# A change to a kernel

A Trainium2 kernel in raw Bass. Each change is traced through the code before it is run; then its result is given, and at the end why.

## The inputs

From the reference program:

~~~python
D_MODEL = 1024
BATCH = 1
SEQ = 256
DEPTH = 2
GLA_HEADS = 4
GLA_DK = 64
GLA_DV = 128
GLA_KEY = GLA_HEADS * GLA_DK
GLA_VAL = GLA_HEADS * GLA_DV
GATE_RANK = 16
GATE_NORMALIZER = 16.0
CHUNK = 64
CONV_CH = 512
CONV_WIDTH = 31
MIX_WIDTH = GLA_VAL + CONV_CH
IN_COLS = 2 * GLA_KEY + 2 * GLA_VAL + GATE_RANK + 2 * CONV_CH
D_FF = 2816
N_EXPERTS = 8
TOP_K = 2
N_DENSE = (DEPTH + 1) // 2
N_MOE = DEPTH // 2
EPS = 1e-6
kernel_name = "hybrid_gla_conformer_moe_trunk"
_drawn_inputs = setup_inputs
def setup_inputs(seed: int = 0) -> dict:
    key = jax.random.key(seed)
    ks = jax.random.split(key, 24)
    f32 = jnp.float32
    nrm = lambda k, s, sc: jax.random.normal(k, s, f32) * sc
    D = D_MODEL
    return {
        "x": jax.random.normal(ks[0], (BATCH, SEQ, D), f32),
        "ln1_w": 1.0 + nrm(ks[1], (DEPTH, D), 0.02),
        "w_in": nrm(ks[2], (DEPTH, D, IN_COLS), D ** -0.5),
        "w_gate_up": nrm(ks[3], (DEPTH, GATE_RANK, GLA_KEY), GATE_RANK ** -0.5),
        "b_gate": nrm(ks[4], (DEPTH, GLA_KEY), 0.1),
        "gla_norm_w": 1.0 + nrm(ks[5], (DEPTH, GLA_DV), 0.02),
        "conv_w": nrm(ks[6], (DEPTH, CONV_WIDTH, CONV_CH), CONV_WIDTH ** -0.5),
        "conv_b": nrm(ks[7], (DEPTH, CONV_CH), 0.02),
        "cn_w": 1.0 + nrm(ks[8], (DEPTH, CONV_CH), 0.02),
        "cn_b": nrm(ks[9], (DEPTH, CONV_CH), 0.02),
        "w_out": nrm(ks[10], (DEPTH, MIX_WIDTH, D), MIX_WIDTH ** -0.5),
        "ln2_w": 1.0 + nrm(ks[11], (DEPTH, D), 0.02),
        "wd_gate": nrm(ks[12], (N_DENSE, D, D_FF), D ** -0.5),
        "wd_up": nrm(ks[13], (N_DENSE, D, D_FF), D ** -0.5),
        "wd_down": nrm(ks[14], (N_DENSE, D_FF, D), D_FF ** -0.5),
        "w_router": nrm(ks[15], (N_MOE, D, N_EXPERTS), D ** -0.5),
        "we_gate": nrm(ks[16], (N_MOE, N_EXPERTS, D, D_FF), D ** -0.5),
        "we_up": nrm(ks[17], (N_MOE, N_EXPERTS, D, D_FF), D ** -0.5),
        "we_down": nrm(ks[18], (N_MOE, N_EXPERTS, D_FF, D), D_FF ** -0.5),
        "final_norm_w": 1.0 + nrm(ks[19], (D,), 0.02),
    }
def setup_inputs(seed=0):
    import zlib
    import numpy as np
    out = dict(_drawn_inputs(seed))
    spreads = {}
    factors = {}
    for name, (base, spread) in spreads.items():
        noise = np.random.default_rng([zlib.crc32(name.encode()), seed]).standard_normal(out[name].shape)
        drawn = base * np.exp(spread * noise) if base else spread * noise
        out[name] = __import__('jax').numpy.asarray(drawn.astype(out[name].dtype))
    for name, factor in factors.items():
        out[name] = (out[name] * factor).astype(out[name].dtype)
    return out
~~~

## The kernel

This version passes the check below. Parts that the changes do not touch are left out, as marked.

~~~python
from contextlib import ExitStack
import concourse.bass as bass
from concourse import mybir
F32 = mybir.dt.float32
F32R = mybir.dt.float32r
I32 = mybir.dt.int32
U8 = mybir.dt.uint8
ALU = mybir.AluOpType
ACT = mybir.ActivationFunctionType
AX = mybir.AxisListType.X
P = 128
UNIT = 2048
# ... lines 13 to 17 left out
def trunk(nc, x, ln1_w, w_in, w_gate_up, b_gate, gla_norm_w, conv_w, conv_b, cn_w, cn_b, w_out,
          ln2_w, wd_gate, wd_up, wd_down, w_router, we_gate, we_up, we_down, final_norm_w, out):
    _, T, D = x.shape
    L, _, IN_COLS = w_in.shape
    RANK, KEY = w_gate_up.shape[1:]
    DV = gla_norm_w.shape[1]
    TAPS, CH = conv_w.shape[1:]
    VAL = w_out.shape[1] - CH
    HEADS = VAL // DV
    DK = KEY // HEADS
    FF = wd_gate.shape[2]
    NE = w_router.shape[2]
    TT, KD, CT, KT = T // P, D // P, CH // P, KEY // P
    HALF = D // 2
    assert (T, D, DK, DV, KEY, L) == (256, 1024, 64, P, 256, 2) and FF % 512 == 256 and NE == 8
# ... lines 33 to 49 left out
    def used(n):
        for l in range(L):
# ... lines 52 to 75 left out
    APART = 16
    QS = APART // 4
    ON_PE = [[1, 2, 3], [1, 2, 3]]
    ctx = ExitStack()
    with ctx:
        def sem(name):
            return ctx.enter_context(nc.semaphore(name))
        def on(stack):
            return lambda name, shape, dt=F32: stack.enter_context(nc.sbuf_tensor(name, shape, dt))
        sb = on(ctx)
# ... lines 86 to 88 left out
        w_lo = [sb(f"w_lo{i}", [P, UNIT], F32R) for i in range(RAW)]
        w_hi = sb("w_hi", [P, RING, UNIT], F32R)
        X = sb("X", [P, TT, D])
        s_t = ExitStack()
        t_mem = on(s_t)("t_mem", [P, 2, KD * T])
        s_t.close()
        t_hi = sb("t_hi", [P, KD, T], F32R)
        t_lo = sb("t_lo", [P, KD, T], F32R)
        lnw = sb("lnw", [P, D])
        ident = sb("ident", [P, P])
        ones = sb("ones", [P, P])
        masks = sb("masks", [P, 8, P], U8)
        taps = sb("taps", [P, L, TAPS, 2])
        ident4 = sb("ident4", [P, 32])
        NPV = KT + 3 * CT + 1
        pv = sb("pv", [P, L, NPV])
        s_gr = ExitStack()
        gr_mem = on(s_gr)("gr_mem", [P, L, 2 * KD * RANK])
        s_gr.close()
        gr_both = sb("gr_both", [P, L, KD, 2, RANK], F32R)
        gr_hi, gr_lo = gr_both[:, :, :, 0, :], gr_both[:, :, :, 1, :]
        wgu = sb("wgu", [2 * RANK, L, KEY])
        rt = sb("rt", [P, KD, NE])
        eps = sb("eps", [P, 1])
        ss = sb("ss", [P, TT])
        rstd = sb("rstd", [P, TT])
        slot_of = sb("slot_of", [P, ITEMS + 1, TT])
        gate_of = sb("gate_of", [P, ITEMS + 1, TT])
        dest_of = sb("dest_of", [P, NE, TT])
# ... lines 118 to 124 stand in the diff
        tap_rows = sc("tap_rows", [P, P])
        pv_rows = sc("pv_rows", [P, P])
        gr_raw = sc("gr_raw", [P, L, KD, RANK])
        rt_raw = sc("rt_raw", [P, KD, NE])
        shift_rows = sc("shift_rows", [P, L, P])
        sc("beside_cu", [P, 2880 - L * P])
        mask_f = sc("mask_f", [P, 8, P])
        s0.close()
        s1 = ExitStack()
        h = on(s1)("h", [P, TT, D])
        s1.close()
        s2 = ExitStack()
        sm = on(s2)
        qk = sm("qk", [P, 2, KT, T])
        o_sq = qk[:].rearrange("p a k t -> p (a k t)")
        qkE = [sm("qkE", [P, 2, KT, T])[:], lnw[:].rearrange("p (a k t) -> p a k t", a=2, k=KT)]
        og = qkE[0].rearrange("p a k t -> p (a k t)")
        Difs = sm("Difs", [P, 2, KT, T])
        cum = sm("cum", [P, KT, T])
        att = sm("att", [P, 2, 2 * TT, P])
        attx = sm("attx", [P, 2, 2, P])
        v = sm("v", [P, TT, VAL])
        PAD = TAPS - 1
        cu = sm("cu", [P, 2, PAD + T])
        acc = sm("acc", [P, CT, T])
        acc_odd = sm("acc_odd", [P, T])
        shifted = sm("shifted", [P, 12, T + APART - 4])
        shift_w = sm("shift_w", [P, QS, 4, 2, 32])
        c_sq = shifted[:].rearrange("p c t -> p (c t)")[:, 0:CT * T]
        c_rms = cum[:, 0, :]
        gr_t = Difs[0:2 * RANK, 1, 0, :]
        cgate = acc[:, 2:4, :]
        o_ss = sm("o_ss", [P, TT * HEADS])
        acc_sum = shifted[:].rearrange("p c t -> p (c t)")[:, CT * T:(CT + 2) * T].rearrange("p (g t) -> p g t", g=2)
        xT = [Difs[:].rearrange("p a k t -> p (a k t)"), att[:].rearrange("p r a i -> p (r a i)")]
        s2.close()
        s3 = ExitStack()
        sd = on(s3)
        dg = sd("dg", [P, 512])
        dact = sd("dact", [P, 512])
        dT_hi = sd("dT_hi", [P, 2, 2, T], F32R)
        dT_lo = sd("dT_lo", [P, 2, 2, T], F32R)
# ... lines 167 to 188 left out
        before = se("before", [P, P])
# ... lines 190 to 193 left out
        YB = ctx.enter_context(nc.psum_tensor("YB", [P, 4, 512], F32))
# ... lines 195 to 199 left out
        first_lnw_ready, first_lnw_turned, first_lnw_columns, first_lnw_spread = (sem(s) for s in (
            "first_lnw_ready", "first_lnw_turned", "first_lnw_columns", "first_lnw_spread"))
        rows_ready, lnw_ready = sem("rows_ready"), sem("lnw_ready")
        gr_ready, small_ready = sem("gr_ready"), sem("small_ready")
        hi_ready, lo_ready, unit_used = sem("hi_ready"), sem("lo_ready"), sem("unit_used")
        first_half_hi, first_half_lo = sem("first_half_hi"), sem("first_half_lo")
        pool_step, consts_ready, turned_rows, params_ready = sem("pool_step"), sem("consts_ready"), sem("turned_rows"), sem("params_ready")
        small_hi, small_lo, router_ready = sem("small_hi"), sem("small_lo"), sem("router_ready")
        squared, rooted, inverted, normed = sem("squared"), sem("rooted"), sem("inverted"), sem("normed")
        h_turned, t_hi_ready, t_lo_ready = sem("h_turned"), sem("t_hi_ready"), sem("t_lo_ready")
        tile_done = sem("tile_done")
        first_half_raw = sem("first_half_raw")
        added = sem("added")
# ... lines 213 to 218 stand in the diff
        conv_step = [sem(f"conv_step{c}") for c in range(2)]
        ident4_ready, shift_w_ready, conv_placed, conv_added, acc_summed = (sem(s) for s in (
            "ident4_ready", "shift_w_ready", "conv_placed", "conv_added", "acc_summed"))
        gate_abs, gate_exp, gate_ln, gate_min, gate_sub, cum_ready = (sem(s) for s in ("gate_abs", "gate_exp", "gate_ln", "gate_min", "gate_sub", "cum_ready"))
        qk_ready, v_ready = sem("qk_ready"), sem("v_ready")
        dif_ready, decay_ready, qkE_ready, level_done, level_read = (sem(s) for s in (
            "dif_ready", "decay_ready", "qkE_ready", "level_done", "level_read"))
        coarse_read = sem("coarse_read")
        o_done, o_squared, o_summed, o_rooted, o_inverted, og_ready, o_gated, o_turned, mix_hi, mix_lo = (sem(s) for s in (
            "o_done", "o_squared", "o_summed", "o_rooted", "o_inverted", "og_ready", "o_gated", "o_turned", "mix_hi", "mix_lo"))
        c_summed, c_centred, c_squared, c_varied, c_rooted, c_inverted, c_scaled, c_silu, c_hi, c_lo = (sem(s) for s in (
            "c_summed", "c_centred", "c_squared", "c_varied", "c_rooted", "c_inverted", "c_scaled", "c_silu", "c_hi", "c_lo"))
        dgate_ready, dact_ready, dT_hi_ready, dT_lo_ready = (sem(s) for s in ("dgate_ready", "dact_ready", "dT_hi_ready", "dT_lo_ready"))
# ... lines 232 to 258 left out
        DVE_CONV = [[(w % 2 if ON_PE[l][0] == 1 else c, c, w) for w in range(TAPS) for c in range(ON_PE[l][0])] for l in range(L)]
        PE_CONV = [[(i, c, h_, q) for i, c in enumerate(ON_PE[l]) for h_ in range(2) for q in range(QS)] for l in range(L)]
        GROUPS_BEFORE = [0, len(ON_PE[0]), len(ON_PE[0]) + len(ON_PE[1])]
        STEPS_BEFORE = [[sum(len([1 for a, _, _ in DVE_CONV[k] if a == chain]) for k in range(l)) for l in range(L + 1)] for chain in range(2)]
# ... lines 263 to 276 left out
        taps_x = gr_mem[:, 0, 0:L * QS * 24].rearrange("p (l q b) -> p l q b", l=L, q=QS)
        def conv_operand(i):
            if i == 0:
                return shift_w[:]
            return t_mem[:, i - 1, HEADS * T:(HEADS + CT) * T].rearrange("p (q b v j) -> p q b v j", q=QS, b=4, v=2)
# ... lines 282 to 289 left out
        def _(sp):
            def small(l):
                sp.dma_start(tap_rows[2 * TAPS * l:2 * TAPS * (l + 1), :], conv_w[l, :, 0:2 * P].rearrange("w (c p) -> w c p", p=P)).then_inc(rows_ready, 16)
                for src, at0, k in ((b_gate, PV_BG, KT), (conv_b, PV_CB, CT), (cn_w, PV_CW, CT), (cn_b, PV_CBB, CT), (gla_norm_w, PV_GN, 1)):
                    r = l * NPV + at0
                    sp.dma_start(pv_rows[r:r + k, :], src[l].rearrange("(c p) -> c p", p=P)).then_inc(rows_ready, 16)
# ... lines 296 to 307 left out
            def load_mixer(l):
                for j, name in enumerate(ORDER[l]):
                    c0 = IN_AT[name]
                    load(BASE[l] + j, w_in[l, :, c0:c0 + 256].rearrange("(k p) c -> p k c", p=P), 8)
                    if l == 0 and j == 0:
                        for layer in range(L):
                            sp.dma_start(gr_raw[:, layer], w_in[layer, :, OFF_R:OFF_R + RANK].rearrange("(k p) c -> p k c", p=P)).then_inc(gr_ready, 16)
                    if l == 0 and j == 1:
                        for layer in range(L):
                            small(layer)
                        sp.dma_start(pv_rows[L * NPV:L * NPV + KD, :], ln2_w[1].rearrange("(k p) -> k p", p=P)).then_inc(rows_ready, 16)
# ... lines 319 to 362 left out
                sp.dma_start(out[0, P * t:P * (t + 1), :], h[:, t, :]).then_inc(out_stored, 16)
            sp.wait_ge(out_stored, 16 * TT)
        norm_weights = [ln1_w[0], ln2_w[0], ln1_w[1], ln2_w[1], final_norm_w]
        @block.gpsimd
        def _(pool):
            steps = [0]
            def step(ins):
                steps[0] += 1
                ins.then_inc(pool_step, 1)
                pool.wait_ge(pool_step, steps[0])
            step(pool.memset(ident[:], 0.0))
            step(pool.affine_select(out=ident[:], in_=ident[:], compare_op=ALU.not_equal, fill=1.0, base=0,
                                    pattern=[[-1, P]], channel_multiplier=1))
            step(pool.memset(eps[:], EPS))
            step(pool.memset(ones[:], 1.0))
            step(pool.memset(shift_rows[:], 0.0))
            for l in range(L):
                for q in range(QS):
                    for ahead in range(2):
                        w0 = APART - 1 + 4 * q - APART * ahead
                        first = max(0, -w0)
                        r0 = 24 * q + ahead
                        pool.dma_start(shift_rows[r0:r0 + 23:2, l, 32 * first:P].rearrange("p (s c) -> p s c", c=32),
                                       conv_w[l, w0 + first:w0 + 4, P:CH].rearrange("s (b c) -> b s c", c=32)).then_inc(shift_rows_ready, 16)
            step(pool.memset(mask_f[:], 0.0))
            for n, s in enumerate(LEVELS[1:]):
                if s:
                    m = mask_f[:, n, :].rearrange("p (b s) -> p b s", s=2 * s)[:, :, s:2 * s]
                    nb = P // (2 * s)
                    step(pool.memset(m, 1.0))
                    step(pool.affine_select(out=m, in_=m, compare_op=ALU.is_ge, fill=0.0, base=0,
# ... lines 394 to 396 left out
                else:
                    step(pool.tensor_copy(mask_f[:, n, :], ident[:]))
# ... lines 399 to 404 left out
            for l in range(L):
# ... lines 406 to 479 left out
        def _(act):
# ... lines 481 to 493 left out
            def preload(func):
                act.activation(idle[:, len(preloads):len(preloads) + 1], eps[:], func)
# ... lines 496 to 514 left out
            def mixer(l):
# ... lines 516 to 573 left out
                def place(i):
                    act.wait_ge(conv_grouped, GROUPS_BEFORE[l] + i + 1)
                    c = ON_PE[l][i]
                    for h_ in range(2):
                        for j in range(2):
                            rows = slice(64 * h_ + 32 * j, 64 * h_ + 32 * (j + 1))
                            act.activation(acc[rows, c, :], conv_bank(l, i)[64 * j:64 * j + 32, T * h_:T * (h_ + 1)], ACT.Identity,
                                           bias=pv[rows, l, PV_CB + c:PV_CB + c + 1]).then_inc(conv_placed, 1)
# ... lines 582 to 601 left out
                if l == 0:
# ... lines 603 to 620 left out
                    coarse(2)
                    hi(b + 11)
                    preload(ACT.Sigmoid)
                    conv_gate(1)
                    preload(ACT.Exp)
                    decays(5)
                    hi(b + 12)
                    decays(6)
                    hi(b + 13)
                    decays(7)
                    preload(ACT.Silu)
                    gates()
                    place(0)
# ... lines 634 to 641 stand in the diff
                    preload(ACT.Sigmoid)
                    conv_gate(0)
                    preload(ACT.Exp)
                    decays(0)
                    decays(1)
                    hi(b + 7)
                    q_k()
                    v_half(0)
                    decays(2)
                    hi(b + 8)
                    v_half(1)
                    coarse(0)
                    hi(b + 9)
# ... lines 655 to 658 left out
                    coarse(2)
                    hi(b + 11)
                    preload(ACT.Sigmoid)
                    conv_gate(1)
                    preload(ACT.Exp)
                    decays(5)
                    hi(b + 12)
                    decays(6)
                    hi(b + 13)
                    decays(7)
                    preload(ACT.Silu)
                    gates()
                    place(0)
# ... lines 672 to 679 stand in the diff
                for t in range(TT):
                    act.wait_ge(c_centred, TT * l + t + 1)
                    act.activation(by_tile[t], acc[:, :, P * t:P * (t + 1)], ACT.Square).then_inc(c_squared, 1)
                for t in range(TT):
                    tok = slice(P * t, P * (t + 1))
                    act.wait_ge(c_varied, TT * l + t + 1)
                    act.activation(c_rms[:, tok], WB[SQUARE_BANK[t]][:, 0:P], ACT.Sqrt, scale=1.0 / CH, bias=eps[:]).then_inc(c_rooted, 1)
                preload(ACT.Silu)
                for t in range(TT):
                    act.wait_ge(c_scaled, TT * l + t + 1)
                    for c in range(CT):
                        act.activation(by_tile[t][:, c, :], acc[:, c, P * t:P * (t + 1)], ACT.Silu,
                                       scale=pv[:, l, PV_CW + c:PV_CW + c + 1], bias=pv[:, l, PV_CBB + c:PV_CBB + c + 1]).then_inc(c_silu, 1)
# ... lines 693 to 695 left out
            act.dma_start(lnw[0:KD, 0:P], ln1_w[0].rearrange("(k p) -> k p", p=P)).then_inc(first_lnw_ready, 16)
# ... lines 697 to 708 left out
            act.wait_ge(gr_ready, 16 * L)
            for l in range(L):
# ... lines 711 to 820 left out
        def _(dve):
# ... lines 822 to 855 left out
                dve.tensor_tensor(X[:, t, :], X[:, t, :], YB[:, 2 * t:2 * t + 2, :].rearrange("p a c -> p (a c)"),
                                  ALU.add).then_inc(added, 1)
            def seam(j, n, behind_first=None):
                dve.wait_ge(tile_done, j)
                residual(0)
                if behind_first is not None:
                    behind_first()
                normalize(j, 0)
                turned(j, 0)
                after_unit(n)
                residual(1)
                normalize(j, 1)
# ... lines 868 to 876 stand in the diff
                    after_unit(number_of(l, "G1"))
                shape = [P, QS, 8, 32]
                some = taps_x[:, l, :, 8 * (ON_PE[l][i] - 1):8 * ON_PE[l][i]]
                dve.tensor_tensor(conv_operand(i).rearrange("p q b v j -> p q (b v) j"),
                                  ident4[:].unsqueeze(1).unsqueeze(1).broadcast_to(shape),
                                  some.unsqueeze(3).broadcast_to(shape), ALU.mult).then_inc(shift_w_ready, 1)
            def mixer(l):
                b = BASE[l]
                def conv_input(g):
                    dve.wait_ge(cgate_ready, 2 * l + g + 1)
                    dve.wait_ge(pads_ready, 3 * (l + 1) + 1)
                    dve.tensor_tensor(acc[:, 2:4, :] if g else cu[:, :, PAD:], cgate, in_bank(f"CA{g}").rearrange("p (c t) -> p c t", c=2),
                                      ALU.mult).then_inc(cu_ready, 1)
                def add_ahead(i):
                    c = ON_PE[l][i]
                    for h_ in range(2):
                        for j in range(2):
                            dve.wait_ge(conv_placed, 4 * (GROUPS_BEFORE[l] + i) + 2 * h_ + j + 1)
                            rows = slice(64 * h_ + 32 * j, 64 * h_ + 32 * (j + 1))
                            part = acc[rows, c, APART:T]
                            dve.tensor_tensor(part, part, conv_bank(l, i)[64 * j + 32:64 * j + 64, T * h_:T * (h_ + 1) - APART],
                                              ALU.add).then_inc(conv_added, 1)
                def sum_groups(g):
# ... lines 900 to 902 left out
                    if g == 0:
                        for chain in range(2):
                            dve.wait_ge(conv_step[chain], STEPS_BEFORE[chain][l + 1])
                        if ON_PE[l][0] == 1:
                            dve.tensor_tensor(acc[:, 0, :], acc[:, 0, :], acc_odd[:], ALU.add).then_inc(odd_added, 1)
# ... lines 908 to 911 left out
                def conv(count):
                    for chain, c, w in DVE_CONV[l][done[0]:done[0] + count]:
                        dst = acc_odd[:] if chain != c else acc[:, c, :]
                        before_it = len([1 for a, _, k in DVE_CONV[l] if a == chain and k < w])
                        if w == 0:
                            dve.wait_ge(cu_ready, 2 * l + c // 2 + 1)
                            dve.tensor_scalar(dst, cu[:, c, 0:T], taps[:, l, 0, c:c + 1],
                                              pv[:, l, PV_CB + c:PV_CB + c + 1], ALU.mult, ALU.add).then_inc(conv_step[chain], 1)
                        elif before_it == 0:
                            dve.tensor_scalar(dst, cu[:, c, w:w + T], taps[:, l, w, c:c + 1], None, ALU.mult).then_inc(conv_step[chain], 1)
                        else:
                            dve.wait_ge(conv_step[chain], STEPS_BEFORE[chain][l] + before_it)
                            dve.scalar_tensor_tensor(out=dst, in0=cu[:, c, w:w + T], scalar=taps[:, l, w, c:c + 1],
                                                     in1=dst, op0=ALU.mult, op1=ALU.add).then_inc(conv_step[chain], 1)
                    done[0] += count
# ... lines 927 to 976 left out
                def level_read_out(n):
                    dve.wait_ge(level_done, 9 * l + n + 1)
                    if n == COARSE:
                        dve.wait_ge(coarse_read, COARSE_READS[-1] * (l + 1))
                    else:
                        dve.wait_ge(level_read, FINE * l + n - COARSE)
                    bank, s = 2 * (n % 2), LEVELS[n]
                    dst, mask = att[:].rearrange("p r a i -> p (r a) i"), masks[:, n - 1:n, :].broadcast_to([P, 4 * TT, P])
                    src = YB[:, bank:bank + 2, :].rearrange("p r (a i) -> p (r a) i", i=P)
                    if s:
                        dst, mask = (a.rearrange("p q (b w) -> p q b w", w=2 * s)[:, :, :, s:] for a in (dst, mask))
                        src = src[:, :, 0:P // 2].rearrange("p q (b w) -> p q b w", w=s)
                    dve.copy_predicated(dst, mask, src).then_inc(level_read, 1)
# ... lines 990 to 1001 stand in the diff
                    dve.tensor_tensor(rt[:], rt_raw[:], YB[:, 2, ln_at:ln_at + KD].unsqueeze(2).broadcast_to([P, KD, NE]),
                                      ALU.mult).then_inc(router_ready, 1)
                    dve.tensor_copy(pv[:].rearrange("p l c -> p (l c)"),
                                    YB[:, 2, pv_at:pv_at + L * NPV]).then_inc(params_ready, 1)
                if l == 0:
                    dve.wait_ge(router_ready, 1)
                dve.wait_ge(gr_done, l + 1)
                dve.tensor_copy(gr_t, YB[0:2 * RANK, 0, 0:T]).then_inc(gr_copied, 1)
                lo(b + 5 if l else b + 2)
                dve.wait_ge(logit_done, l + 1)
                dve.wait_ge(gate_abs, KT * (l + 1))
                for k in range(KT):
# ... lines 1014 to 1017 left out
                dve.wait_ge(gate_min, l + 1)
                dve.tensor_tensor(cum[:], cum[:], Difs[:, 0], ALU.subtract).then_inc(gate_sub, 1)
                dve.wait_ge(gate_sub, l + 1)
                if l == 0:
                    dve.wait_ge(pool_step, 4)
                for k in range(KT):
                    for t in range(TT):
                        c = cum[:, k, P * t:P * (t + 1)]
                        ins = dve.tensor_tensor_scan(c, ones[:], c, 0.0, ALU.mult, ALU.add)
                ins.then_inc(cum_ready, 1)
                if l == 0:
                    lo(b + 3)
                differences(0)
# ... lines 1031 to 1040 stand in the diff
                    differences(3)
                    lo(b + 7)
                    conv_weights(0, 0)
                    decayed(2)
                    differences(4)
                    lo(b + 8)
                    decayed(3)
                    differences(5)
# ... lines 1049 to 1055 stand in the diff
                    lo(b + 10)
                    decayed(5)
                    level_read_out(4)
                    differences(7)
                    decayed(6)
                    lo(b + 11)
# ... lines 1062 to 1082 stand in the diff
                else:
                    lo(b + 6)
                    conv_input(0)
                    conv(12)
                    decayed(0)
                    decayed(1)
                    differences(2)
                    differences(3)
                    lo(b + 7)
                    decayed(2)
                    differences(4)
                    lo(b + 8)
                    decayed(3)
                    differences(5)
# ... lines 1097 to 1103 stand in the diff
                    lo(b + 10)
                    decayed(5)
                    level_read_out(4)
                    differences(7)
                    decayed(6)
                    lo(b + 11)
# ... lines 1110 to 1128 stand in the diff
                lo_half(b + 12, 0)
                for t in range(TT):
                    tok = slice(P * t, P * (t + 1))
                    dve.wait_ge(c_summed, TT * l + t + 1)
                    dve.scalar_tensor_tensor(out=acc[:, :, tok], in0=WB[SUM_BANK[t]][:, 0:P].unsqueeze(1).broadcast_to([P, CT, P]),
                                             scalar=-1.0 / CH, in1=acc[:, :, tok], op0=ALU.mult, op1=ALU.add).then_inc(c_centred, 1)
                lo_half(b + 12, 1)
                for t in range(TT):
                    tok = slice(P * t, P * (t + 1))
                    dve.wait_ge(c_rooted, TT * l + t + 1)
                    dve.reciprocal(c_rms[:, tok], c_rms[:, tok]).then_inc(c_inverted, 1)
                    dve.wait_ge(c_inverted, TT * l + t + 1)
                    dve.tensor_tensor(acc[:, :, tok], acc[:, :, tok], c_rms[:, tok].unsqueeze(1).broadcast_to([P, CT, P]),
# ... lines 1142 to 1154 left out
            dve.tensor_copy(lnw[:, P:P + KD], YB[:, 1, 0:KD]).then_inc(first_lnw_columns, 1)
# ... lines 1156 to 1164 left out
            dve.wait_ge(small_hi, L)
            for l in range(L):
# ... lines 1167 to 1220 left out
            def step(ins):
                steps[0] += 1
                ins.then_inc(route_step, 1)
                dve.wait_ge(route_step, steps[0])
            chosen, score, first, prefer, sorted_lg, sorted_score, second, comb, place, over, rank = (rout[:, k] for k in range(1, 12))
# ... lines 1226 to 1242 left out
            lg = YB[:, 0, 0:TT * KD * NE].rearrange("p (t e) -> p t e", t=TT)[:, :, 0:NE]
# ... lines 1244 to 1263 left out
            step(dve.tensor_tensor(place, YB[:, 1, 0:TT * NE].rearrange("p (t e) -> p t e", t=TT), chosen, ALU.mult))
            for t in range(TT):
                ins = dve.tensor_scalar(sel[:, t, :], slot_no[:], place[:, t, 0:1], None, ALU.is_equal)
# ... lines 1267 to 1310 left out
            step(dve.tensor_copy(slot_of[:, 0:NE, :].rearrange("p e t -> p t e"), place))
# ... lines 1312 to 1351 left out
            def tables(part):
# ... lines 1353 to 1359 left out
                if part in (1, 2):
                    table, values = (slot_of, place) if part == 1 else (gate_of, comb)
# ... lines 1362 to 1440 left out
        def _(pe):
# ... lines 1442 to 1449 left out
            def channels_unit(n, bank, between=None):
                hi, lo = (w.rearrange("p (k c) -> p k c", k=KD) for w in unit(n))
                for f in range(2):
# ... lines 1453 to 1455 left out
                    for k in range(KD):
# ... lines 1457 to 1459 left out
                        ins = pe.matmul(dst, hi[:, k, cols], t_lo[:, k, :], start=False, stop=(k == KD - 1))
                ins.then_inc(unit_used, 1)
            def narrow(dst, both, j):
                for k in range(KD):
# ... lines 1464 to 1467 left out
                    ins = pe.matmul(dst, small, t_lo[:, k, :], start=False, stop=(k == KD - 1))
                return ins
            def tokens_half(n, bank, t, j=None, within=None):
                if n == 0 and t == 0:
                    hi, lo = w_hi[:, hi_slot(0), :].rearrange("p (k c) -> p k c", k=KD), w_lo[0][:].rearrange("p (k c) -> p k c", k=KD)
                else:
                    hi, lo = (w.rearrange("p (k c) -> p k c", k=KD) for w in unit(n))
                dst = bank[:, 256 * t:256 * (t + 1)]
                for k in range(KD):
# ... lines 1477 to 1488 left out
                    ins = pe.matmul(dst, t_lo[:, k, tok], hi[:, k, :], start=False, stop=(k == KD - 1))
# ... lines 1490 to 1551 left out
            def turn_x(t, halves):
                for g in halves:
# ... lines 1554 to 1557 left out
                    for k in range(4):
                        c0 = P * (4 * g + k)
                        ins = pe.transpose(turn_bank(3, 2 * t + g)[:, P * k:P * (k + 1)], X[:, t, c0:c0 + P], ident[:])
                    ins.then_inc(x_turned, 1)
            def logits(t, g):
# ... lines 1563 to 1565 left out
                for k in range(4 * g, 4 * g + 4):
                    cols = NE * (KD - k)
                    at0 = (KD * NE) * t
                    ins = pe.matmul(YB[:, 0, at0:at0 + cols], xT[t][:, P * k:P * (k + 1)], rt[:, k:KD, :].rearrange("p k e -> p (k e)"),
                                    start=(k == 0), stop=(k == KD - 1))
                return ins
            def turn_h(j, t):
                pe.wait_ge(normed, TT * j + t + 1)
                for g in range(2):
# ... lines 1575 to 1577 left out
                    for k in range(4):
                        ins = pe.transpose(turn_bank(j, q)[:, P * k:P * (k + 1)], h[:, t, P * (4 * g + k):P * (4 * g + k + 1)], ident[:])
# ... lines 1580 to 1583 left out
            def mixer(l):
# ... lines 1585 to 1597 left out
                def conv(count):
                    for i, c, h_, q in PE_CONV[l][done[0]:done[0] + count]:
                        if done[0] == 0:
                            pe.wait_ge(v_ready, 2 * (l + 1))
                        if done[0] % (2 * QS) == 0:
                            if c == 1:
                                pe.wait_ge(shifted_ready[0], 16 * 16 * (FIRST_BEFORE[l] + 1))
                            else:
                                pe.wait_ge(shifted_ready[1], 16 * 16 * (l + 1))
                            pe.wait_ge(shift_w_ready, GROUPS_BEFORE[l] + i + 1)
                            if i == 2:
                                pe.wait_ge(conv_placed, 4 * (GROUPS_BEFORE[l] + 1))
                                pe.wait_ge(conv_added, 4 * (GROUPS_BEFORE[l] + 1))
                        for j in range(2):
                            ins = pe.matmul(conv_bank(l, i)[64 * j:64 * (j + 1), T * h_:T * (h_ + 1)],
                                            conv_operand(i)[:, q, 2 * h_ + j].rearrange("p v j -> p (v j)"),
                                            shifted[:, 4 * (c - 1) + 2 * h_ + j, 4 * q:4 * q + T],
                                            start=(q == 0), stop=(q == QS - 1))
                        done[0] += 1
                        if done[0] % (2 * QS) == 0:
                            ins.then_inc(conv_grouped, 1)
# ... lines 1619 to 1637 left out
                def turn_heads():
                    pe.wait_ge(o_gated, l + 1)
                    for hd in range(HEADS):
                        for t in range(TT):
                            a = HEADS * t + hd
                            c0 = T * (hd % 2) + P * t
                            ins = pe.transpose(WB[hd // 2][:, c0:c0 + P], o_sq[:, DV * a:DV * (a + 1)], ident[:])
                    ins.then_inc(o_turned, 1)
                def level(n):
# ... lines 1647 to 1661 left out
                    for place, hp, js, is_ in pairs:
                        for r in range(2):
                            rows = slice(DK * r, DK * (r + 1))
                            bank = YB[:, 2 * (n % 2) + r, :]
                            queries, width = src[rows, 1, hp, is_], P
                            if 1 <= n < 8:
                                queries, width = queries.rearrange("p (b w) -> p b w", w=2 * LEVELS[n])[:, :, LEVELS[n]:], P // 2
                            ins = pe.matmul(bank[:, P * place:P * place + width], src[rows, 0, hp, js], queries, start=True, stop=True)
                    ins.then_inc(level_done, 1)
                if l == 0:
                    def unread_ones(count):
                        for _ in range(count):
                            pe.matmul(YB[:, 0, 0:P], ident[:], ones[:], start=True, stop=True)
                    unread_ones(2)
                    pe.wait_ge(first_lnw_ready, 16)
                    pe.transpose(YB[:, 1, 0:KD], lnw[0:KD, 0:P], ident[0:KD, 0:KD]).then_inc(first_lnw_turned, 1)
                    unread_ones(1)
                    pe.wait_ge(first_lnw_columns, 1)
                    for k in range(KD):
                        ins = pe.transpose(YB[:, 2 + k // 4, P * (k % 4):P * (k % 4 + 1)], lnw[:, P + k:P + k + 1].broadcast_to([P, P]), ident[:])
# ... lines 1682 to 1685 left out
                    turn_h(0, 1)
                    unread_ones(3)
                tokens_tile("V0", 0, 2 * l)
                if l:
                    tokens_tile("V1", 0, within=lambda: turn_h(2, 1))
                if l == 0:
                    pe.wait_ge(small_hi, L)
                    pe.wait_ge(small_lo, L)
                narrow(YB[0:2 * RANK, 0, 0:T], gr_both[:, l], 2 * l).then_inc(gr_done, 1)
                if l == 0:
                    turn_params()
                    tokens_tile("V0", 1)
                channels("CA0", between=gate_logits)
# ... lines 1699 to 1705 stand in the diff
                    tokens_tile("V1", 1)
                else:
                    tokens("V1")
                level(0)
                level(1)
                pe.wait_ge(cu_ready, 2 * l + 1)
                channels("CA1", between=lambda: level(2))
                channels("CB1", between=lambda: level(3))
                gates_tile(0, 0)
                level(4)
                gates_tile(0, 1)
                level(5)
                gates_tile(1, 0)
# ... lines 1719 to 1722 left out
                conv(8)
                heads()
                conv(11)
                turn_heads()
                conv(5)
# ... lines 1728 to 1730 left out
                    pe.wait_ge(acc_summed, 2 * l + g + 1)
                    for t in range(TT):
                        ins = pe.matmul(WB[SUM_BANK[t]][:, 0:P], ones[:], acc_sum[:, g, P * t:P * (t + 1)], start=(g == 0), stop=(g == 1))
                        if g:
                            ins.then_inc(c_summed, 1)
                down_unit(b + N_IN, t_hi, t_lo, 0, True, between=lambda: channel_sums(0), late=lambda: channel_sums(1))
                for t in range(TT):
                    pe.wait_ge(c_squared, TT * l + t + 1)
                    for c in range(CT):
                        ins = pe.matmul(WB[SQUARE_BANK[t]][:, 0:P], ones[:], c_sq[:, T * c + P * t:T * c + P * (t + 1)],
                                        start=(c == 0), stop=(c == CT - 1))
                    ins.then_inc(c_varied, 1)
                down_unit(b + N_IN + 1, t_hi, t_lo, 2, False)
# ... lines 1744 to 1754 stand in the diff
            tokens_half(n, WB[0], 0, 1)
            tokens_half(n + 1, WB[2], 0, within=lambda: turn_h(1, 1))
            tokens_half(n, WB[0], 1, 1)
            tokens_half(n + 1, WB[2], 1)
            n += 2
            for c in range(1, CHUNKS):
                if c >= 2:
                    pe.wait_ge(dact_ready, c - 1)
                channels_unit(n, WB[c % 2])
                if c == 1:
                    pe.wait_ge(added, TT)
                    pe.wait_ge(dact_ready, 1)
                    for f in range(2):
                        for t in range(TT):
                            ins = pe.transpose(YB[:, 0, T * f + P * t:T * f + P * (t + 1)],
                                               dact[:, 256 * t + P * f:256 * t + P * (f + 1)], ident[:])
# ... lines 1771 to 1825 left out
            def expert(i, prev, stored=True):
                for u, (what, c, part) in enumerate(plan):
# ... lines 1828 to 1831 left out
                    if what != "down":
# ... lines 1833 to 1835 left out
                        for k in range(4):
                            start, stop = k0 + k == 0, k0 + k == KD - 1
# ... lines 1838 to 1869 left out
                    if u in TURN:
                        tc = TURN.index(u)
                        pe.wait_ge(eact_ready, i * EC + (tc + 2))
                        for f in range(4 if tc < EC - 1 else 2):
                            ins = pe.transpose(YB[:, 3, P * f:P * (f + 1)], eact[:, P * f:P * (f + 1)], ident[:])
# ... lines 1875 to 1881 left out
                    if u == LAST_UNITS[0]:
                        pe.wait_ge(xg_ready, i * 16 + 16)
                        for g in range(2):
                            for k in range(4):
                                ins = pe.transpose(WB[2 * g][:, P * k:P * (k + 1)], xg[:, P * (4 * g + k):P * (4 * g + k + 1)], ident[:])
# ... lines 1887 to 1916 left out
~~~

## The check

Each version is built for the chip and then run in the instruction-level simulator with its race detector on. The run must end, and the outputs must be finite and agree with the reference within bounds. A version can fail by a data race, a semaphore race, a deadlock, NaN or inf, wrong values, a read of memory that it has not written, or a refusal by the build. The simulator fills memory that was never written with NaN and refuses most reads of bytes that still belong to an earlier tile. The race detector takes semaphore waits and drains, with what follows from them, as order. Queue order serves between TensorE's matmuls and transposes, except in the row-tile case below; on another engine it does not order a compute instruction's write after an earlier compute instruction's read, whatever the distance. It also counts as data races, when nothing orders them, two engines on one PSUM bank and 32-partition quadrant, reads included; two matmuls from different row tiles of one tiling mode into one bank and quadrant; and two Pool instructions in which different Q7 cores both read or both write the same 16 partitions, the cores being counted from each operand's start partition. A wait on an engine's compute instruction covers its earlier compute instructions. Most reads of SBUF or PSUM bytes last written under another tensor's name are refused, padding included.

## Change 1, to the kernel above

~~~diff
--- before.py
+++ after.py
@@ -118,7 +118,7 @@
         dest_at = sb("dest_at", [P, 2], I32)
         meta = sb("meta", [P, 1 + EXTRA + 1], I32)
         number = sb("number", [P, EXTRA, NE])
-        idle = sb("idle", [P, 40])
+        idle = sb("idle", [P, 48])
         s0 = ExitStack()
         sc = on(s0)
         sc("beside_h", [P, TT, D])
@@ -213,6 +213,7 @@
         half_done, half_added, x_turned, xT_ready = sem("half_done"), sem("half_added"), sem("x_turned"), sem("xT_ready")
         gr_done, gr_copied, logit_done = (sem(s) for s in ("gr_done", "gr_copied", "logit_done"))
         cgate_ready, cu_ready, pads_ready = (sem(s) for s in ("cgate_ready", "cu_ready", "pads_ready"))
+        shift_turned, taps_x_ready = sem("shift_turned"), sem("taps_x_ready")
         shift_rows_ready, shift_pads, conv_grouped, odd_added = (sem(s) for s in (
             "shift_rows_ready", "shift_pads", "conv_grouped", "odd_added"))
         shifted_ready = [sem(f"shifted_ready{g}") for g in range(2)]
@@ -634,8 +635,8 @@
                     preload(ACT.Sqrt)
                     head_squares()
                     head_roots()
+                    place(1)
                     head_hi()
-                    place(1)
                     place(2)
                     hi(b + N_MIX)
                 else:
@@ -672,8 +673,8 @@
                     preload(ACT.Sqrt)
                     head_squares()
                     head_roots()
+                    place(1)
                     head_hi()
-                    place(1)
                     place(2)
                     hi(b + N_MIX)
                 by_tile = [c_sq.rearrange("p (c t) -> p c t", c=CT)[:, :, P * t:P * (t + 1)] for t in range(TT)]
@@ -868,9 +869,14 @@
                 turned(j, 1)
             def after_unit(n):
                 dve.wait_ge(unit_used, used(n))
+            def shifted_taps():
+                dve.wait_ge(shift_turned, 1)
+                dve.wait_ge(gr_done, 1)
+                dve.tensor_copy(taps_x.rearrange("p l q b -> p (l q b)"), YB[:, 3, 0:L * QS * 24]).then_inc(taps_x_ready, 1)
             def conv_weights(l, i):
                 if l == 0 and i == 0:
                     dve.wait_ge(ident4_ready, 1)
+                    dve.wait_ge(taps_x_ready, 1)
                 if l:
                     dve.wait_ge(conv_grouped, GROUPS_BEFORE[l])
                 if i:
@@ -990,12 +996,9 @@
                 if l:
                     lo(b + 4)
                 if l == 0:
-                    dve.wait_ge(turned_rows, 2 + L)
-                    dve.wait_ge(gr_done, 1)
-                    dve.tensor_copy(taps_x.rearrange("p l q b -> p (l q b)"), YB[:, 2, 0:L * QS * 24])
-                    taps_at = L * QS * 24
-                    pv_at = taps_at + L * TAPS * 2
-                    dve.tensor_copy(taps[:].rearrange("p l w c -> p (l w c)"), YB[:, 2, taps_at:pv_at])
+                    dve.wait_ge(turned_rows, 2)
+                    pv_at = L * TAPS * 2
+                    dve.tensor_copy(taps[:].rearrange("p l w c -> p (l w c)"), YB[:, 2, 0:pv_at])
                     dve.tensor_reduce(ident4[:], ident[:].rearrange("p (s j) -> p j s", s=4), AX, ALU.add).then_inc(ident4_ready, 1)
                     ln_at = pv_at + L * NPV
                     dve.wait_ge(small_ready, 16 * 3)
@@ -1031,10 +1034,12 @@
                 differences(1)
                 if l == 0:
                     lo(b + 4)
+                    shifted_taps()
                     conv_input(0)
                     lo(b + 5)
                     conv(6)
                     lo(b + 6)
+                    conv(7)
                     decayed(0)
                     decayed(1)
                     differences(2)
@@ -1049,7 +1054,7 @@
                     lo(b + 9)
                     conv(2)
                     decayed(4)
-                    conv(14)
+                    conv(12)
                     conv_input(1)
                     level_read_out(3)
                     differences(6)
@@ -1062,21 +1067,18 @@
                     level_read_out(5)
                     decayed(7)
                     level_read_out(6)
-                    conv(3)
+                    level_read_out(7)
+                    level_read_out(8)
                     conv_weights(0, 1)
                     conv_weights(0, 2)
-                    level_read_out(7)
-                    level_read_out(8)
-                    conv(1)
+                    conv(4)
                     add_ahead(0)
                     head_sums(0)
                     head_sums(1)
                     head_gates()
-                    conv(2)
+                    add_ahead(1)
                     head_lo(0)
                     head_lo(1)
-                    conv(3)
-                    add_ahead(1)
                     sum_groups(0)
                     add_ahead(2)
                     sum_groups(1)
@@ -1097,7 +1099,7 @@
                     lo(b + 9)
                     conv(2)
                     decayed(4)
-                    conv(14)
+                    conv(12)
                     conv_input(1)
                     level_read_out(3)
                     differences(6)
@@ -1110,19 +1112,18 @@
                     level_read_out(5)
                     decayed(7)
                     level_read_out(6)
+                    level_read_out(7)
+                    level_read_out(8)
                     conv_weights(1, 1)
                     conv_weights(1, 2)
-                    level_read_out(7)
-                    level_read_out(8)
                     add_ahead(0)
                     head_sums(0)
                     head_sums(1)
                     head_gates()
-                    conv(2)
+                    add_ahead(1)
                     head_lo(0)
                     head_lo(1)
-                    conv(1)
-                    add_ahead(1)
+                    conv(5)
                     sum_groups(0)
                     add_ahead(2)
                     sum_groups(1)
@@ -1699,7 +1700,10 @@
                 channels("CB0")
                 if l == 0:
                     pe.wait_ge(params_ready, 1)
+                    turn_shift_rows()
                 channels("Q")
+                if l == 0:
+                    pe.wait_ge(taps_x_ready, 1)
                 channels("K")
                 if l:
                     tokens_tile("V0", 1)
@@ -1744,11 +1748,16 @@
                 last_two(2 * l + 1, b + N_IN + 2, [(t_hi, t_lo, HEADS), (t_hi, t_lo, HEADS + 2)])
             def turn_params():
                 pe.wait_ge(rows_ready, 16 * (6 * L + 1))
-                pe.wait_ge(shift_rows_ready, 16 * L * QS * 2)
                 at0 = 0
-                for rows, n in ((shift_rows[:, 0, :], 24 * QS), (shift_rows[:, 1, :], 24 * QS), (tap_rows[:], L * TAPS * 2), (pv_rows[:], L * NPV + KD)):
+                for rows, n in ((tap_rows[:], L * TAPS * 2), (pv_rows[:], L * NPV + KD)):
                     pe.transpose(YB[:, 2, at0:at0 + n], rows[0:n, :], ident[0:n, 0:n]).then_inc(turned_rows, 1)
                     at0 += n
+            def turn_shift_rows():
+                pe.wait_ge(shift_rows_ready, 16 * L * QS * 2)
+                n = 24 * QS
+                for l in range(L):
+                    ins = pe.transpose(YB[:, 3, n * l:n * (l + 1)], shift_rows[0:n, l, :], ident[0:n, 0:n])
+                ins.then_inc(shift_turned, 1)
             pe.wait_ge(pool_step, 4)
             mixer(0)
             n = DENSE0
~~~

### Trace

1. Hunks in order.
- `idle` grows from 40 to 48 columns, 32 bytes per partition.
- Semaphores `shift_turned` and `taps_x_ready` are added.
- ACT: `place(1)` moves ahead of `head_hi()` in both layers.
- DVE: `shifted_taps()` copies YB bank 3, columns 0:192, to `taps_x`; `conv_weights(0, 0)` waits `taps_x_ready`.
- DVE parameter block: the `turned_rows` wait drops from 2 + L to 2, the early `gr_done` wait goes, `pv_at` becomes 124 and the taps copy starts at column 0.
- DVE, layers 0 and 1: `conv(...)` counts are redistributed; `level_read_out(7)` and `(8)` precede `conv_weights(l, 1)` and `(l, 2)`; `add_ahead(1)` comes earlier.
- PE: `turn_shift_rows()` runs after CB0 and the `params_ready` wait; `taps_x_ready` is waited before K; the `shift_rows_ready` wait leaves `turn_params`.

2. Conv counts. `ON_PE[l][0] == 1`, so `DVE_CONV[l]` has 31 entries, all of c = 0. Layer 0 was 6+2+14+3+1+2+3 = 31 and is now 6+7+2+12+4 = 31. Layer 1 was 12+2+14+2+1 = 31 and is now 12+2+12+5 = 31. The even chain has 16 steps and the odd chain 15. The last steps precede `sum_groups(0)`, which waits both `conv_step` totals. That wait also covers the `cu` reads before layer 1 rewrites `cu`. Counts agree.

3. Parameter columns. `turn_params` writes tap rows at 0:124 and `pv_rows` at 124:124+38, with NPV = 2+12+1 = 15 and KD = 8. DVE reads taps at 0:124, `pv` at 124:154 and the norm at `ln_at` = 154. Two transposes give `turned_rows` = 2. Offsets agree. The later `router_ready` wait covers the taps copy ahead of it for `conv`.

4. `taps_x` is `gr_mem[:, 0, 0:192]`, inside layer 0's 256 floats of `gr_both`. PE's reader is `narrow(... gr_both[:, l] ...)`, which raises `gr_done`, and `shifted_taps` waits it. The write and the later reads both go through `gr_mem`. `conv_weights(0, 0)` waits `taps_x_ready`, and that covers every later DVE reader. Closed.

5. Could moving `place(1)` make a cycle? PE's `conv(8)` finishes group 0. `conv(11)` covers steps 8 to 18, so group 1 ends at step 15, and group 2 then waits `conv_placed` and `conv_added` 4 (layer 0). DVE's `add_ahead(0)` supplies the latter before `head_sums`. `place(1)` waits `conv_grouped` 2, which precedes group 2. `add_ahead(1)` waits `conv_placed` up to 8 and follows `head_gates`. None of this waits on `head_hi`. No cycle shows.

6. `shift_rows` is now read later. Do its bytes survive until then? It is scratch in stack `s0`, which closes and is reused by `s2` from the same base. In floats per partition, `s0` lays out:
- `beside_h` 0:2048
- `tap_rows` 2048:2176
- `pv_rows` 2176:2304
- `gr_raw` (2·8·16 = 256) 2304:2560
- `rt_raw` (64) 2560:2624
- `shift_rows` (2·128) 2624:2880

`s2` lays out `qk` 0:1024, `qkE` 1024:2048, `Difs` 2048:3072. `Difs[:, 1, 0, :]` begins at 2048+512, so it is 2560:2816. All sizes are multiples of 128 bytes except none here, so no padding shifts them; the +32 bytes of `idle` move both stacks alike.

7. `gr_t = Difs[0:2 * RANK, 1, 0, :]` is therefore partitions 0:32, floats 2560:2816. It overlaps `rt_raw` entirely and `shift_rows` at 2624:2816, on partitions 0 to 31. The existing `if l == 0: dve.wait_ge(router_ready, 1)` just ahead of the `gr_t` copy agrees with that map, since `rt_raw` lies there too.

8. Who writes `shift_rows`? Pool's memset, then 2·4·2 = 16 DMAs, each `.then_inc(shift_rows_ready, 16)`. For q = 0, `r0` = 0 or 1, with rows up to 22 or 23; for q = 1, rows start at 24. So several DMAs land in partitions 0:32, in columns that `gr_t` covers.

9. What ordered them against `gr_t` before? PE waited `shift_rows_ready` 256 inside `turn_params`, transposed the rows, and raised `turned_rows`; DVE waited 2 + L = 4 of them before the `gr_t` copy. That ordered both the DMA writes and PE's read.

10. After the change DVE waits `turned_rows` 2, whose transposes read only `tap_rows` and `pv_rows` after `rows_ready`. It then waits `small_ready`, `router_ready` and `gr_done`, and executes `dve.tensor_copy(gr_t, YB[0:2 * RANK, 0, 0:T])`. None of these printed waits carries `shift_rows_ready`. The Trainium skill's DMA page says only the full completion semaphore shows that data has landed, so elapsed time orders nothing. DMA writes into partitions 0:32 and the DVE write of the same bytes are unordered. Lines 399 to 404 of Pool's stream are left out, but no printed wait passes such an order to DVE.

11. PE's read is also wrong. `channels("CA0", between=gate_logits)` comes before CB0, and gate logits are made from `gr_t`. So `turn_shift_rows`, after CB0, reads partitions 0:96 of `shift_rows` when rows 0:32 have been rewritten under `Difs`. Full DVE writes by `differences(1)` into `Difs` wait on the gate chain and not on `shift_turned`, so they too can collide with the transposes. `shifted_taps` waits `shift_turned` only after `differences(1)`.

12. Remaining: bank 3. PE waits `taps_x_ready` before K; the bank of each channel unit is in lines left out. DVE reaches `shifted_taps` after `differences(1)` and `lo(b + 4)`; whether either waits on K is not printed.

13. Ranking. The earliest fault is the `gr_t` copy over bytes whose DMA writes nothing printed orders before it. The read of `shift_rows` through `Difs` bytes follows later in PE's stream. The forecast is a data race, with the stale read as second candidate.

Verdict before the run: it fails with a data race (chance of passing: 4 in 100).

### Result

The version failed with a data race.

~~~text
RaceCondition: Single-core race (core 0)
WRITE(Difs) without proper synchronization with prior op WRITE(shift_rows) which is Pool instruction #10, but this WRITE is only synchronized with Pool instructions through #9.
Prior Instruction I-1008 :  PL Memset wait:S[pool_step]>=4 out=[dt.float32@shift_rows_set:[[256, 128], [1, 256]]] mode=Const constant=0  update:S[pool_step]++1
Current Instruction I-3277 : DVE TensorCopy wait:S[gr_done]>=1 out=[dt.float32@Difs_set+512:[[1024, 32], [1, 256]]] in=[dt.float32@YB_set:[[2048, 32], [1, 256]]]  update:S[gr_copied]++1
~~~

## Trying a fix

Steps 6 to 10 found this fault. DVE I-3277 writes `Difs` floats 512:768 on 32 partitions, which is `gr_t` over `shift_rows`. Pool memset #10, I-1008, filled those bytes; DVE's ordering reaches only Pool #9, because `turned_rows` 2 no longer carries `shift_rows_ready`. The rows need bytes that stay free until `shift_turned`.

~~~diff
--- before.py
+++ after.py
@@ -127,7 +127,8 @@
         gr_raw = sc("gr_raw", [P, L, KD, RANK])
         rt_raw = sc("rt_raw", [P, KD, NE])
+        sc("beside_cu", [P, 2880])
+        mask_f = sc("mask_f", [P, 8, P])
+        sc("beside_shift_w", [P, 4864])
         shift_rows = sc("shift_rows", [P, L, P])
-        sc("beside_cu", [P, 2880 - L * P])
-        mask_f = sc("mask_f", [P, 8, P])
         s0.close()
         s1 = ExitStack()
~~~

`mask_f` stays at 5504:6528 and `shift_rows` moves to 11392:11648, inside `shift_w` at about 11212:12236, so the scratch peak does not grow. DVE first writes `shift_w` in `conv_weights(0, 0)`, after `shifted_taps` waited `shift_turned`, which carries the DMAs and the memset. `gr_t` and `differences` no longer touch the rows. The remaining risk is a hidden clash in YB bank 3, whose other users are partly left out, or in the regrouped convolution; the pass is likely. Chance of passing: 78 in 100.

The patched version passed the check.

The pass confirms the placement; the patched version was not run on a chip. The patch cures the fault: `shift_rows` gets bytes that DVE does not write before `shift_turned`, no wait is added, and no part of the change is given up. The forecast left bank 3 open because its users are partly left out; the pass settles that for the simulator. The regrouped `conv` counts were not tested alone.

## Why change 1 failed

The deciding rule, from the stated check and the message, is that two writes of the same bytes from different queues need a semaphore path between them, whatever names the bytes carry. Before the change that path ran through PE: it waited `shift_rows_ready`, transposed the rows and raised `turned_rows`, and DVE waited `2 + L` of those before the `gr_t` copy. A chip would likely be harmed too (not run): `gate_logits`, inside CA0, consumes `gr_t` before the later transposes, so they would read overwritten bytes of `shift_rows`.

The trace in hindsight. The forecast was right. Steps 6 to 10 decided it, with the overlapping offsets and the lost `turned_rows` wait of 4. The trace named the DMA writes as the earlier party, while the message names the memset ahead of them; the missing order is the same. Step 11's claim that `differences(1)` waits "on the gate chain and not on `shift_turned`" rests partly on left-out lines, as does where `gate_logits` waits for `gr_t`. Its second fault, the late read of `shift_rows` through `Difs` bytes, was not reached by the run, and the patched version does not have it. The pass of the patched version, which leaves these parts alone, also settles the doubts of steps 5 and 12, the `place(1)` order and bank 3, for the simulator.

To carry over. When a reader of scratch memory is moved later, or a wait on that reader is lowered or dropped, work out which later tensors reuse those bytes and whether the waits that remain still order their first write after the earlier writes and reads.
